# A change to a kernel

A Trainium2 kernel in raw Bass. Each change is traced through the code before it is run; then its result is given, and at the end why.

## The inputs

From the reference program:

~~~python
D_MODEL = 1024
BATCH = 1
SEQ = 1024
DEPTH = 1
HEAD_A = 64
N_HEADS_A = 8
C_A = N_HEADS_A * HEAD_A
R_DECAY = 64
R_ICLR = 64
R_VRES = 32
GN_EPS = HEAD_A * 1e-5
C_B = 512
CONV_W = 3
C_C = 512
POOL_WINDOWS = (2, 4, 8, 16)
N_POOL_GROUPS = 4
G_C = C_C // N_POOL_GROUPS
N_BRANCH = 3
BRANCH_W = 512
NORM_EPS = 1e-6
N_RWKV_IN = 4 * C_A + R_DECAY + R_ICLR
N_CONV_IN = 4 * C_B
N_POOL_IN = 2 * C_C
N_GATE_IN = N_BRANCH * D_MODEL
N_IN = N_RWKV_IN + N_CONV_IN + N_POOL_IN + N_GATE_IN
HEAD_DIM = 64
ATTN_HEADS = 8
ATTN_KV_HEADS = 2
ATTN_GROUP = ATTN_HEADS // ATTN_KV_HEADS
RET_HEADS = 8
ATTN_WIDTH = ATTN_HEADS * HEAD_DIM
KV_WIDTH = ATTN_KV_HEADS * HEAD_DIM
RET_WIDTH = RET_HEADS * HEAD_DIM
MIX_WIDTH = ATTN_WIDTH + RET_WIDTH
IN_PROJ = ATTN_WIDTH + 2 * KV_WIDTH + 4 * RET_WIDTH
WINDOW = 128
BLOCK = 128
RET_CHUNK = 128
ROPE_THETA = 10000.0
D_FF = -(-8 * D_MODEL // (3 * 256)) * 256
EPS = 1e-6
NEG_INF = -1e30
_drawn_inputs = setup_inputs
def setup_inputs(seed=0):
    out = dict(first_inputs(seed))
    for name, value in second_inputs(seed + 1).items():
        if name != "x":
            out[name + "_2"] = value
    return out
def setup_inputs(seed=0):
    import zlib
    import numpy as np
    out = dict(_drawn_inputs(seed))
    spreads = {}
    factors = {'rwkv_w_up': 8.0,
     'rwkv_a0': 3.438,
     'rwkv_gn_b': 6.503,
     'attn_norm_w_2': 4.329,
     'q_norm_w_2': 8.0,
     'k_norm_w_2': 8.0,
     'attn_sink_2': 8.0,
     'ret_norm_w_2': 8.0,
     'ffn_norm_w_2': 5.326}
    for name, (base, spread) in spreads.items():
        noise = np.random.default_rng([zlib.crc32(name.encode()), seed]).standard_normal(out[name].shape)
        drawn = base * np.exp(spread * noise) if base else spread * noise
        out[name] = __import__('jax').numpy.asarray(drawn.astype(out[name].dtype))
    for name, factor in factors.items():
        out[name] = (out[name] * factor).astype(out[name].dtype)
    return out
~~~

## The kernel

This version passes the check below. Parts that the changes do not touch are left out, as marked.

~~~python
from contextlib import ExitStack
import numpy as np
import concourse.bass as bass
from concourse import mybir
F32 = mybir.dt.float32
F32R = mybir.dt.float32r
ALU = mybir.AluOpType
ACT = mybir.ActivationFunctionType
AX = mybir.AxisListType
# ... lines 10 to 16 stand in the diff
KAPPA = float(np.exp(-0.5))
EPS = 1e-6
GN_EPS = 64 * 1e-5
PAR = {}
_n = 0
for _name, _w in (("mu", 17), ("w0", 4), ("a0", 4), ("k_k", 4), ("k_a", 4), ("r_k", 4),
                  ("gn_w", 4), ("gn_b", 4), ("conv_w", 12), ("pool_s", 4), ("qn", 1), ("kn", 1),
                  ("rn", 4), ("lf_p", 4), ("lb_p", 4), ("lf_r", 8), ("lb_r", 8), ("sink", 8)):
    PAR[_name] = (_n, _n + _w)
    _n += _w
# ... lines 27 to 33 stand in the diff
CSE = {}
_n = 0
for _name, _w in (("amask", 384), ("reln", 128), ("relm", 128), ("rampf", 128), ("rampb", 128),
                  ("colz", 1), ("colm", 1)):
# ... lines 38 to 42 left out
class Program:
# ... lines 44 to 49 left out
        self.clock = {e: 0.0 for e in self.queue}
        self.ends = {}
        self.n_ops = 0
    def expected(self, waits):
        return max([self.ends[t] for t in flat(waits)], default=0.0)
    def op(self, eng, fn, waits=(), sig=True, key=None, inc=1, ns=100.0, after=None):
        start = max(self.clock[eng], self.expected(waits) + (SEEN_BY_PE if eng == "pe" else 0.0))
        self.clock[eng] = start + ns
        need = {}
        for t in flat(waits):
            s, v = t
            if self.met[eng].get(s, 0) < v:
                self.met[eng][s] = need[s] = v
        tok = None
        if sig:
            key = key or eng
            self.count[key] = self.count.get(key, 0) + inc
            if key not in self.sems:
                self.sems[key] = self.ctx.enter_context(self.nc.semaphore("s_" + key))
            tok = (key, self.count[key])
            self.ends[tok] = start + ns + (SEEN[eng] if after is None else after)
        self.n_ops += 1
        self.queue[eng].append((sorted(need.items()), fn, (key, inc) if sig else None))
        return tok
# ... lines 74 to 91 left out
        P = Program(nc, ctx)
# ... lines 93 to 109 left out
def emit(nc, P, ctx, D, upto):
    def size(ap):
        return int(np.prod(ap.shape[1:]))
    def vec_ns(eng, n):
        return n / 0.96 + 70 if eng == "dve" else n * 2.15 + 150
    def mm(out, lhsT, rhs, start, stop, w=(), sig=False):
        n = size(rhs)
        if rhs.dtype == F32R:
            ns = max(107.0, n / 2.4) + 3
        elif size(lhsT) <= 64:
            ns = 28 + n / 1.2
        else:
            ns = n / 0.6 + 5 if n >= 128 else 172.0 if n > 16 else 200.0
        return P.op("pe", lambda e: e.matmul(out, lhsT, rhs, start=start, stop=stop,
                                             skip_group_check=True), w, sig, ns=ns)
    def tr(out, in_, ident, w=(), sig=False):
        return P.op("pe", lambda e: e.transpose(out, in_, ident), w, sig, ns=110)
    def act(out, in_, func, w=(), sig=True, **kw):
        ns = size(out) / 1.2 + 100 + 95 * sum(not isinstance(kw.get(q, 0.0), float) for q in ("scale", "bias", "accum_out"))
        return P.op("act", lambda e: e.activation(out, in_, func, **kw), w, sig, ns=ns)
    def tt(out, a, b, op, w=(), sig=True, eng="dve"):
        ns = vec_ns(eng, size(out)) if op != ALU.pow else 300 + 165.0 * size(out)
        return P.op(eng, lambda e: e.tensor_tensor(out, a, b, op), w, sig, ns=ns)
    def ts(out, a, s1, s2, op0, op1=None, w=(), sig=True, eng="dve"):
        ns = vec_ns(eng, size(out))
        if op1 is None:
            return P.op(eng, lambda e: e.tensor_scalar(out, a, s1, None, op0), w, sig, ns=ns)
        return P.op(eng, lambda e: e.tensor_scalar(out, a, s1, s2, op0, op1), w, sig, ns=ns)
    def stt(out, a, s, b, op0, op1, w=(), sig=True):
        return P.op("dve", lambda e: e.scalar_tensor_tensor(out, a, s, b, op0, op1), w, sig,
                    ns=vec_ns("dve", size(out)) + 60 * (not isinstance(s, float)))
    def reduce(out, a, w=(), sig=True):
        return P.op("dve", lambda e: e.tensor_reduce(out, a, AX.X, ALU.add), w, sig, ns=vec_ns("dve", size(a)))
    def cp(out, a, w=(), sig=True, eng="dve"):
        return P.op(eng, lambda e: e.tensor_copy(out, a), w, sig, ns=vec_ns(eng, size(out) * (1.5 if eng == "pool" else 1)))
    def memset(ap, v, w=(), sig=True, eng="dve"):
        return P.op(eng, lambda e: e.memset(ap, v), w, sig, ns=vec_ns(eng, size(ap)))
    dram_writes = []
    def dma(out, in_, key, w=(), eng="sp", wr=False):
        n = int(np.prod(out.shape)) * 4
        t = P.op(eng, lambda e: e.dma_start(out, in_), w, True, key, 16, ns=475, after=2000 + n / 180)
        if wr:
            dram_writes.append(t)
        return t
    def bcast(ap, n, axis):
        return widen(ap.unsqueeze(axis), axis, n)
# ... lines 156 to 161 left out
    B0, BW, B1 = base, base + 65536, base + 65536 + 2048 * (NRAW + 2 * NSPL)
    class Bump:
        def __init__(self, lo, hi):
            self.at, self.hi = lo, hi
        def __call__(self, name, shape, dt=F32):
            n = int(np.prod(shape[1:])) * 4
            t = nc.alloc_sbuf_tensor_at(name, shape, dt, offset=self.at)
            self.at += n + (-n) % 32
            assert self.at <= self.hi, (name, self.at, self.hi)
            return t
# ... lines 172 to 180 left out
    par = mc("par", [128, NPAR])
    drv = mc("drv", [128, 40])
    expo = mc("expo", [128, 16])
    m1_small = mc("m1_small", [128, 32])
# ... lines 185 to 190 stand in the diff
    def p_(name, i=0):
        return par[:, PAR[name][0] + i:PAR[name][0] + i + 1]
    ident = c_("ident")
# ... lines 194 to 197 left out
    tok = {}
    sb_free = [None] * 4
    sb_busy = [False] * 4
    def bank_get():
        i = min((P.expected(sb_free[i]), i) for i in range(4) if not sb_busy[i])[1] if not all(sb_busy) else None
        if i is None:
            return None
        sb_busy[i] = True
        return i, SB[i], sb_free[i]
    def bank_put(i, t):
        sb_free[i] = t
        sb_busy[i] = False
    def get_bank(res, *need):
        yield need
        while True:
            b = bank_get()
            if b is not None:
                break
            yield
        res.append(b)
        yield b[2]
    def wait_for(key):
        while key not in tok:
            yield
    def wait_while(f):
        while f():
            yield
    def wait_u(key, u):
        if u >= 0:
# ... lines 227 to 237 stand in the diff
                except StopIteration:
                    sides.remove(g)
# ... lines 240 to 242 left out
                    break
        if idle:
# ... lines 245 to 251 stand in the diff
    def drain():
        while sides:
# ... lines 254 to 260 left out
    def w_dma(upto_n):
        while wdma_n[0] < min(upto_n, len(wlist)):
            n = wdma_n[0]
            src = wlist[n]
            free = wtok[n - NRAW] if n >= NRAW else None
# ... lines 266 to 301 left out
        for ti, (KTs, _) in enumerate(tiles):
# ... lines 303 to 316 left out
        for ti, n, q, k, part in order:
# ... lines 318 to 360 left out
    for kind, p in order1:
# ... lines 362 to 367 left out
    for n, kind, d in order_br:
        if kind == "g":
            wlist += [wtile(w_in, k0, 4, GB + n * 1024 + d * 128) for k0 in (0, 4)]
        else:
# ... lines 372 to 378 stand in the diff
        for k0 in (0, 4):
            wlist.append(wtile2(w_in2, k0, j, j + 4) if kind == "aq" else wtile(w_in2, k0, 4, col2[kind] + j * 128))
# ... lines 381 to 411 left out
    t_cst = [dma(cst[:, idc[0]:idc[1]], D["cst"][:, idc[0]:idc[1]], "cst")]
# ... lines 413 to 416 left out
    t_par, t_wup, t_pw, t_pf = [], [], [], []
# ... lines 418 to 427 left out
        t1 = act(xj[:], xs[i % NXS][:], ACT.Square, [x_tok[i], xj_tok[0]], accum_out=ss[:, i:i + 1])
        xj_tok[0] = t1
        t2 = rstd_chain(ss[:, 8 + i:9 + i], ss[:, i:i + 1], t1, 1.0 / 1024, EPS)
        t3 = stt(xn[i % NXN][:], xs[i % NXS][:], ss[:, 8 + i:9 + i], g_row[:], ALU.mult, ALU.mult,
                 [t2, t_g, xn_free[i % NXN], x_tok[i]])
# ... lines 433 to 436 left out
        b, bank, fr = bank_get()
# ... lines 438 to 442 left out
        src = bank.rearrange("p (k t) -> p k t", k=4)
# ... lines 444 to 450 left out
        return None if any(t is None for t in toks) else toks
    def h_rdy(k, t0, t1):
        return ready([h_tok.get((i, k // 4)) for i in range(t0 // 128, t1 // 128)])
    a_done, t_init, t_drv = [], [], []
# ... lines 455 to 481 left out
    def pr(name):
        return par[:, PAR[name][0]:PAR[name][1]]
# ... lines 484 to 488 left out
    m1 = Bump(B2, end)
# ... lines 490 to 495 left out
    BK = m1("BK", [128, 8, 2, 64])
    assert m1.at >= B2 + 0
    m1.at = max(m1.at, phA_top)
# ... lines 499 to 502 left out
    RAV = m1("RAV", [128, 16, 3, 64])
    Cc = m1("Cc", [128, 512])
    Ee = m1("Ee", [128, 8, 65])
    ta_ = m1("ta_", [128, 512])
# ... lines 507 to 512 stand in the diff
    Ntmp = m1("Ntmp", [32, 256])
    X11t = m1("X11t", [32, 16, 32])
    X22c = m1("X22c", [32, 16, 32])
    V1 = m1("V1", [32, 512])
    Nt = nc.alloc_sbuf_tensor_at("Nt", [32, 32, 32], F32, offset=m1.at - 4096)
# ... lines 518 to 523 stand in the diff
    rsx = kp
# ... lines 525 to 538 stand in the diff
        sb_busy[2] = sb_busy[3] = True
        tok["init"] = t_init
    kr_free = {"k": None, "r": None, "v": None, "twad": None}
    def shift_evac(kind, p, dst):
        mucol = {"r": 0, "k": 4, "v": 8, "wdad": 16}[kind] + p
        def gen(i, done):
# ... lines 545 to 548 left out
            elif kind != "wdad":
                yield from wait_u("prep", 2 * p - 1)
            src = DP[i]
# ... lines 552 to 573 left out
    def prep(p, hf):
        u = 2 * p + hf
        sl = slice(hf * HT, hf * HT + HT)
# ... lines 577 to 586 left out
        i, bk, fr = r.pop()
# ... lines 588 to 596 left out
        i, bk, fr = r.pop()
        t2 = mm(bk, wup[64:128, p * 128:(p + 1) * 128], twad[64:128, sl], True, True, [fr], True)
        t_e = act(Ee[:, :, 1:65], c3, ACT.Exp, [t, prev, t_init])
# ... lines 600 to 605 left out
        i, bk, fr = r.pop()
# ... lines 607 to 614 left out
        i, bk, fr = r.pop()
        for j in range(4):
            t3 = tr(bk[:, j * 128:(j + 1) * 128], rsx[:, j * 128:(j + 1) * 128], ident, [fr, t], j == 3)
# ... lines 618 to 625 left out
        t_b = stt(bk3, bk3, 0.5, ei3, ALU.mult, ALU.mult, [t, t_i])
        t_a = stt(RAV[:, cs, 1, :], kkn[:].rearrange("p (c t) -> p c t", c=8), -1.0, Ee[:, :, 0:64],
# ... lines 628 to 630 left out
        t_k = tt(BK[:, :, 1, :], kp[:].rearrange("p (c t) -> p c t", c=8), ei3, ALU.mult, [t_kp])
        kr_free["k"] = t_kp
        yield from wait_for(("r", p))
        zprev = tok.get(("Z", u - 2))
        t_rk = stt(rk[:], rb[:, sl], p_("r_k", p), kp[:], ALU.mult, ALU.mult, [tok["r", p], t_kp])
# ... lines 636 to 644 stand in the diff
        t_bv = tt(BV[u % 2][:].rearrange("p (c t) -> p c t", c=8), bk.rearrange("p (c t) -> p c t", c=8),
# ... lines 646 to 652 stand in the diff
        na = NA[u % 2]
        yield from wait_for(("prep", u))
# ... lines 655 to 658 left out
        for h in range(2):
            hr = slice(64 * h, 64 * h + 64)
# ... lines 661 to 699 left out
        t2 = cp(Nt[0:16], Nn[0:16].rearrange("p s t -> p t s"), [t, tok.get(("inv", u - 1)), tok.get(("mg", u - 1))], eng="dve")
# ... lines 701 to 713 left out
    def stage(p, hf):
# ... lines 715 to 717 left out
        yield from wait_for(("prep", u))
# ... lines 719 to 753 left out
        i, bk, fr = r.pop()
# ... lines 755 to 767 left out
        i, bk, fr = r.pop()
# ... lines 769 to 777 left out
        i, bk, fr = r.pop()
# ... lines 779 to 786 left out
        xs_ = 64 - 64 * (u % 2)
# ... lines 788 to 835 left out
        xs_ = 64 - 64 * (u % 2)
# ... lines 837 to 866 left out
        t2 = act(Yy[:], Yt[:], ACT.Square, [t, st["yy_free"]])
        yield t2
        t2 = reduce(sm[:, 8:16], Yy[:].rearrange("p (a f) -> p a f", a=8), [t2])
        t2 = ts(sm[:, 8:16], sm[:, 8:16], 1.0 / 64, 4096 * GN_EPS, ALU.mult, ALU.add, [t2])
        t2 = tt(sm[:, 8:16], sm[:, 8:16], expo[:, 0:8], ALU.pow, [t2], eng="pool")
        yield t2
        t2 = tt(Yt[:].rearrange("p (a f) -> p a f", a=8), Yt[:].rearrange("p (a f) -> p a f", a=8),
                bcast(sm[:, 8:16], 64, 2), ALU.mult, [t2])
        r = []
        yield from get_bank(r, t2)
        i, bk, fr = r.pop()
# ... lines 878 to 881 left out
        t4 = act(Yy[:], bk, ACT.Identity, [t3], scale=p_("gn_w", p), bias=p_("gn_b", p))
        bank_put(i, t4)
        t5 = tt(Yy[:], Yy[:], BV[u % 2][:], ALU.add, [t4])
        tok["GN", u] = t5
        sl = slice(hf * HT, hf * HT + HT)
# ... lines 887 to 1005 left out
    R1, R2 = B2, B2 + 65536
# ... lines 1007 to 1021 left out
    small = m3("small", [128, 128])
    R4 = m3.at
    w1_done = []
    def w1_end():
        for key in [("GN", 7), ("chain", 7), ("Z", 7), ("de", 7), ("ypre", 3, 1)] + [(k, p) for k in ("yb", "yc", "z") for p in range(4)]:
            yield from wait_for(key)
# ... lines 1028 to 1095 left out
    m6 = Bump(R2 + 32768, R2 + 40960)
    cosT = m6("cosT", [128, T])
    sinT = m6("sinT", [128, T])
# ... lines 1099 to 1105 stand in the diff
    def e_init():
        t_cse.append(dma(cse[:], D["cse"], "cse", [w1_done]))
# ... lines 1108 to 1114 stand in the diff
        yield from wait_for("ya")
        t_cos.append(dma(cosT[:], D["cos"], "cos", [tok["ya"]]))
# ... lines 1117 to 1122 left out
    for kind in ("cc", "cu", "cb", "cz"):
        evs1[kind] = lambda p, kind=kind: conv_evac(kind, p)
    for kind in ("pu", "pz"):
# ... lines 1126 to 1128 left out
    for kind, p in order1[2:]:
# ... lines 1130 to 1137 left out
    for n, kind, d in order_br:
# ... lines 1139 to 1223 left out
        t2 = act(junk[:], xo[j][:], ACT.Square, [t1, bfree["junk"], dep], accum_out=ss2[:, 16 + i:17 + i])
        bfree["junk"] = t2
        t2 = rstd_chain(ss2[:, 24 + i:25 + i], ss2[:, 16 + i:17 + i], t2, 1.0 / 1024, EPS)
        yield t2
        t3 = stt(xr[j][:], xo[j][:], ss2[:, 24 + i:25 + i], g_n[0][:], ALU.mult, ALU.mult, [t2, g_n[1], dep])
# ... lines 1229 to 1235 left out
    d_done = []
# ... lines 1237 to 1247 left out
        return
    m5 = Bump(R1, R2)
# ... lines 1250 to 1279 stand in the diff
        yield from get_bank(r, t_sq)
        i, bk, fr = r.pop()
        for j in range(8):
            t = mm(bk[:, 2 * j:2 * j + 2], rot[:, j * 128:(j + 1) * 128], sel2, True, True, [fr, t_sq], j == 7)
        yield t
# ... lines 1285 to 1291 stand in the diff
            yield from get_bank(r, t)
            i, bk, fr = r.pop()
# ... lines 1294 to 1297 left out
            sl = slice(hf * HT, hf * HT + HT)
            t3 = stt(buf[:, sl], buf[:, sl], wcol, bk, ALU.mult, ALU.mult, [t2, w_tok])
            bank_put(i, t3)
# ... lines 1301 to 1322 stand in the diff
        for g in range(2):
            yield from get_bank(r, t_buf)
            i, bk, fr = r.pop()
            for j in range(4):
                t = tr(bk[:, j * 128:(j + 1) * 128], buf[:, (4 * g + j) * 128:(4 * g + j + 1) * 128], ident,
                       [fr, t_buf], j == 3)
            yield t
            t2 = act(dst[:, 4 * g:4 * g + 4, :], bk.rearrange("p (c f) -> p c f", c=4), ACT.Copy, [t, free])
            bank_put(i, t2)
            out.append(t2)
        res.append(out)
# ... lines 1334 to 1414 stand in the diff
            r = []
            yield from get_bank(r, tn[h])
            bi, bk, fr = r.pop()
# ... lines 1418 to 1434 left out
        bi, bk, fr = pvb[j, g]
# ... lines 1436 to 1447 left out
    def pv_evac(j, g, pv):
        yield pv
# ... lines 1450 to 1458 stand in the diff
        bank_put(bi, t2)
# ... lines 1460 to 1475 stand in the diff
                g, free = (cosT, sinT)[p - 1], [tok[kind, 3] for kind in ("rq", "rk", "aq")]
            yield tok["ret_o", p]
            t1 = act(g[:], DP[i], ACT.Tanh, [done, free], scale=0.5)
            t2 = stt(g[:], g[:], 1.0, DP[i], ALU.add, ALU.mult, [t1])
            dp_free[i] = t2
# ... lines 1481 to 1487 stand in the diff
        def gen(i, done):
            buf, name = (qr, "qr") if kind == "rq" else (kr, "kr")
            yield done
            yield from wait_u("ret_s", p - 1)
# ... lines 1492 to 1510 stand in the diff
    def ret_stream():
        for p in range(4):
            yield from ret_pair(p)
    rt = {"o": [d_done]}
    def ret_pair(p):
# ... lines 1516 to 1541 stand in the diff
            for j in range(4):
                c = 4 * g + j
                t = tr(bk[:, j * 128:(j + 1) * 128], k[:, c * 128:(c + 1) * 128], ident, [fr, tok["rk", p]], j == 3)
            yield t
# ... lines 1546 to 1588 stand in the diff
                hr = slice(64 * h, 64 * h + 64)
                yield from get_bank(r, tok["rq", p])
                i, bk, fr = r.pop()
                for j in range(4):
                    cc = slice((4 * g + j) * 128, (4 * g + j + 1) * 128)
# ... lines 1594 to 1631 stand in the diff
    w2_tok = {}
    def w2_stream():
        for kh in range(2):
            yield from wait_while(lambda: n_last + 2 * kh + 1 not in wused)
            free = [wused[n_last + 2 * kh], wused[n_last + 2 * kh + 1]]
# ... lines 1637 to 1643 left out
            for k in range(4 * kh, 4 * kh + 4):
                yield tl[k]
# ... lines 1646 to 1652 stand in the diff
    dense([([4, 4], evs2[kind](j)) for kind, j in order2[:2]], Hhi, Hlo, n_rdy, AFTER)
    for kind, j in order2[2:-2]:
# ... lines 1655 to 1757 left out
def constants():
    c = np.zeros((128, NCST), np.float32)
    i = np.arange(128)
    def put(name, a):
        c[:, CST[name][0]:CST[name][1]] = a
    put("ident", np.eye(128))
# ... lines 1764 to 1770 stand in the diff
        win = 2 << p
        n = win - 1
# ... lines 1773 to 1792 left out
def lay_out(inputs):
    I = {k: np.ascontiguousarray(v) for k, v in inputs.items() if np.asarray(v).size}
    par = np.zeros((128, NPAR), np.float32)
    def put(name, a):
        par[:, PAR[name][0]:PAR[name][1]] = a
# ... lines 1798 to 1808 left out
    put("kn", np.tile(I["k_norm_w_2"].reshape(64, 1), (2, 1)))
# ... lines 1810 to 1815 left out
    put("sink", np.tile(I["attn_sink_2"].reshape(8), (128, 1)))
    c, pf, e, cos, sin = constants()
    A = {"cst": c, "pfix": pf, "cse": e, "cos": cos.astype(np.float32), "sin": sin.astype(np.float32), "par": par,
# ... lines 1819 to 1823 left out
def kernel(**inputs):
# ... lines 1825 to 1828 left out
    for name, a in lay_out(inputs).items():
        a = np.ascontiguousarray(a)
        arrays[f"in_{name}_dram"] = a
        D[name] = nc.dram_tensor(f"in_{name}_dram", a.shape, mybir.dt.from_np(a.dtype), kind="ExternalInput").ap()
# ... lines 1833 to 1836 left out
~~~

## The check

Each version is built for the chip and then run in the instruction-level simulator with its race detector on. The run must end, and the outputs must be finite and agree with the reference within bounds. A version can fail by a data race, a semaphore race, a deadlock, NaN or inf, wrong values, a read of memory that it has not written, or a refusal by the build. The simulator fills memory that was never written with NaN and refuses most reads of bytes that still belong to an earlier tile.

## Change 1, to the kernel above

~~~diff
--- before.py
+++ after.py
@@ -10,7 +10,8 @@
 T = 1024
 HT = 512
 FILL1 = (6, 6, 6, 10)
-MARGIN = 0.0
+ORDER2 = ("aq", "rk", "rv", "rq")
+MARGIN = {1: 0.0, 2: 50.0}
 NXS, NXN = 5, 3
 NRAW, NSPL = 3, 4
 WARM = 16
@@ -27,7 +28,7 @@
 NPAR = _n
 CST = {}
 _n = 0
-for _name, _w in (("ident", 128), ("bones", 128), ("maskA", 128), ("rst", 512), ("sel2", 2)):
+for _name, _w in (("ident", 128), ("sel2", 8), ("bones", 128), ("maskA", 128), ("rst", 512), ("pad", 8)):
     CST[_name] = (_n, _n + _w)
     _n += _w
 NCST = _n
@@ -185,6 +186,7 @@
     B2 = mc.at
     PS = ctx.enter_context(nc.psum_tensor("PS", [128, 4096], F32))
     DP = [PS[:, 0:1024], PS[:, 1024:2048]]
+    LO, HI = slice(0, 64), slice(64, 128)
     SB = [PS[:, 2048 + 512 * i:2560 + 512 * i] for i in range(4)]
     def c_(name):
         return cst[:, CST[name][0]:CST[name][1]]
@@ -227,11 +229,12 @@
             yield from wait_for((key, u))
     sides = []
     held = {}
+    margin = [MARGIN[1]]
     def slot(idle=False):
         n_ops = P.n_ops
         for g in list(sides):
             for _ in range(8):
-                if P.expected(held.get(g)) + MARGIN > P.clock["pe"]:
+                if P.expected(held.get(g)) + margin[0] > P.clock["pe"]:
                     break
                 try:
                     held[g] = next(g)
@@ -245,7 +248,7 @@
             wait_n[0] += 1
             assert wait_n[0] < 20000, "stuck"
             ahead = [P.expected(held[g]) for g in sides if held.get(g) is not None]
-            ahead = [t + MARGIN for t in ahead if t + MARGIN > P.clock["pe"]]
+            ahead = [t + margin[0] for t in ahead if t + margin[0] > P.clock["pe"]]
             if P.n_ops == n_ops:
                 P.clock["pe"] = min(ahead) if ahead else P.clock["pe"] + 200
     wait_n = [0]
@@ -372,7 +375,7 @@
             wlist.append(wtile(w_br[n], 0, 4, d * 128))
     order2 = [("ak", 0), ("av", 0)]
     for p in range(4):
-        order2 += [("aq", p), ("rk", p), ("rv", p), ("rq", p)]
+        order2 += [(kind, p) for kind in ORDER2]
     order2 += [("rg", p) for p in range(4)]
     col2 = {"ak": 512, "av": 640, "rq": 768, "rk": 1280, "rv": 1792, "rg": 2304}
     for kind, j in order2[:-2]:
@@ -507,6 +510,8 @@
     kkn = m1("kkn", [128, 512])
     kp = m1("kp", [128, 512])
     rk = m1("rk", [128, 512])
+    kkn_r = nc.alloc_sbuf_tensor_at("kkn_r", [128, 512], F32R, offset=m1.at - 6144)
+    rk_r = nc.alloc_sbuf_tensor_at("rk_r", [128, 512], F32R, offset=m1.at - 2048)
     BV = [m1(f"BV{i}", [128, 512]) for i in range(2)]
     Tt = m1("Tt", [64, 16, 64])
     Nn = m1("Nn", [32, 32, 32])
@@ -518,6 +523,7 @@
     Xs = [m1(f"Xs{i}", [128, 2, 64]) for i in range(2)]
     Yy = m1("Yy", [128, 512])
     Yt = m1("Yt", [128, 512])
+    bones_r = m1("bones_r", [128, 128], F32R)
     sm = m1("sm", [128, 16])
     ECs = [m1(f"EC{i}", [64, 2, 8]) for i in range(2)]
     rsb = m1("rsb", [128, 8])
@@ -525,14 +531,14 @@
     cu = m1("cu", [128, T + 16])
     cy = m1("cy", [128, T])
     cz = m1("cz", [128, T])
-    bones, maskA, sel2, rst = c_("bones"), c_("maskA"), c_("sel2"), c_("rst")
+    bones, maskA, sel2, rst = c_("bones"), c_("maskA"), c_("sel2")[:, 0:2], c_("rst")
     def init_w1():
         init_drv()
         t_init.extend([memset(Ee[:, :, 0:1], 1.0),
                        memset(cu[:, 0:16], 0.0),
                        memset(WU[64:128, :, :, 0:64], 0.0, [a_done]),
                        memset(Tt[32:64, :, 0:32], 0.0),
-                       memset(Xs[0][0:64], 0.0)])
+                       memset(Xs[0][0:64], 0.0), act(bones_r[:], bones, ACT.Copy, [t_cst])])
         for hh in range(2):
             t_init.extend([cp(Xs[i][64:128, hh, :], cst[64:128, CST["ident"][0] + 64:CST["ident"][0] + 128], [t_cst])
                            for i in range(2)])
@@ -636,9 +642,12 @@
         t_r = tt(RAV[:, cs, 0, :], rb[:, sl].rearrange("p (c t) -> p c t", c=8), Ee[:, :, 1:65], ALU.mult,
                  [t_e, zprev])
         kr_free["r"] = t_r
-        yield from get_bank(r, t_rk)
+        t_hi = act(kkn_r[:], rk[:], ACT.Copy, [t_rk, t_a])
+        t_lo = tt(rk_r[:], rk[:], kkn[:], ALU.subtract, [t_hi])
+        yield from get_bank(r, t_lo)
         i, bk, fr = r.pop()
-        t = mm(bk, bones, rk[:], True, True, [fr, t_rk], True)
+        mm(bk, bones_r[:], kkn_r[:], True, False, [fr, t_hi, t_init])
+        t = mm(bk, bones_r[:], rk_r[:], False, True, [t_lo], True)
         yield from wait_for(("v", p))
         yield from wait_u("GN", u - 2)
         yield [t, tok["v", p]]
@@ -646,7 +655,7 @@
                   RAV[:, cs, 2, :], ALU.mult, [t, tok["v", p], tok.get(("GN", u - 2))])
         bank_put(i, t_bv)
         kr_free["wdad"] = None
-        tok["prep", u] = [t_b, t_a, t_k, t_r, t_bv, t_e, t_rk]
+        tok["prep", u] = [t_b, t_a, t_k, t_r, t_bv, t_e]
     def invert(p, hf):
         u = 2 * p + hf
         cb = hf * 8
@@ -1099,7 +1108,7 @@
     def e_(name):
         return cse[:, CSE[name][0]:CSE[name][1]]
     lfp, lbp, lfr, lbr = small[:, 0:4], small[:, 4:8], small[:, 8:16], small[:, 16:24]
-    gfp, gbp, zf, zbk = small[:, 24:28], small[:, 28:32], small[:, 32:40], small[:, 40:48]
+    gfb, zf, zbk = small[:, 24:32], small[:, 32:40], small[:, 40:48]
     qn8 = small[:, 48:49]
     st2, mxs = small[:, 64:80], small[:, 80:104]
     t_cos, t_sin, t_cse, t_ld, t_g2, t_z = [], [], [], [], [], []
@@ -1108,7 +1117,7 @@
         for dst, name in ((lfp, "lf_p"), (lbp, "lb_p"), (lfr, "lf_r"), (lbr, "lb_r")):
             t_ld.append(stt(dst, pr(name), -1.0, pr(name), ALU.mult, ALU.min, [w1_done, t_par]))
         t_ld.append(ts(qn8, p_("qn"), 0.125, None, ALU.mult))
-        t_g2.extend([act(gfp, lfp, ACT.Exp, [t_ld], scale=128.0), act(gbp, lbp, ACT.Exp, scale=128.0)])
+        t_g2.extend([act(gfb[hr], l_[hr], ACT.Exp, [t_ld], scale=128.0) for hr, l_ in ((LO, lfr), (HI, lbr))])
         yield t_cse
         tz = [ts(zf, lfr, e_("colz"), None, ALU.mult, None, [t_ld, t_cse]), ts(zbk, lbr, e_("colm"), None, ALU.mult)]
         t_z.extend([act(zf, zf, ACT.Exp, [tz]), act(zbk, zbk, ACT.Exp, [tz])])
@@ -1250,30 +1259,31 @@
     YMhi = m5("YMhi", [128, 8, T], F32R)
     YMlo = m5("YMlo", [128, 8, T], F32R)
     m6 = Bump(R2, R2 + 32768)
-    kT = m6("kT", [128, T])
+    kk = [m6("kk0", [128, T], F32R), nc.alloc_sbuf_tensor_at("kk1", [128, T], F32R, offset=R1 + 12288)]
+    klo = nc.alloc_sbuf_tensor_at("klo", [128, T], F32R, offset=R1 + 32768 + 12288)
     vtk = m6("vtk", [128, 8, 128])
-    qb = [m6(f"qb{i}", [128, T]) for i in range(2)]
-    smx = [m6(f"smx{i}", [128, 2, 384]) for i in range(2)]
+    qs = m6("qs", [128, 2, T], F32R)
+    qb = [nc.alloc_sbuf_tensor_at(f"qb{i}", [128, T], F32, offset=m6.at - 8192 + 4096 * i) for i in range(2)]
+    smx = [m6(f"smx{i}", [128, 2, 388]) for i in range(2)]
+    smx.append(nc.alloc_sbuf_tensor_at("smx2", [128, 2, 388], F32, offset=B1 + 4 * CST["bones"][0]))
+    assert CST["bones"][0] + 776 <= NCST
     vrt = m6("vrt", [128, 8, 128])
     kr = m6("kr", [128, T])
-    kxf = m6("kxf", [128, 4, 128])
+    xif, xib = m6("xif", [128, 128]), m6("xib", [128, 128])
     m6 = Bump(R2 + 40960, R3)
     rot = m6("rot", [128, T])
-    kxb = m6("kxb", [128, 4, 128])
-    inn = [nc.alloc_sbuf_tensor_at("inn0", [128, 512], F32, offset=B1 + 4 * CST["rst"][0]), m6("inn1", [128, 512])]
+    kx = m6("kx", [128, 4, 2, 128])
+    inn = [nc.alloc_sbuf_tensor_at(f"inn{i}", [128, 512], F32, offset=m6.at - 4096 + 2048 * i) for i in range(2)]
     Dm = Bump(R4, end)("Dm", [128, 2, 128])
-    xif, xib = Dm[:, 0, :], Dm[:, 1, :]
     ro = [nc.alloc_sbuf_tensor_at(f"ro{p}", [128, T], F32, offset=R1 + 16384 + 4096 * p) for p in range(4)]
-    m7 = Bump(R1 + 32768 + 12288, R2)
+    m7 = Bump(R1 + 32768 + 16384, R2)
+    qx = m7("qx", [128, 2, T])
+    ST = m7("ST", [128, 8, 2, 64])
     qr = m7("qr", [128, T])
-    qxf = m7("qxf", [128, T])
-    qxb = m7("qxb", [128, T])
-    STf = m7("STf", [128, 8, 128])
-    STb = m7("STb", [128, 8, 128])
     def n_rdy(k, t0, t1):
         return ready([n_tok.get((i, k // 4)) for i in range(t0 // 128, t1 // 128)])
-    bf = {"qb": [d_done, d_done], "rot": d_done, "vb": d_done, "kr": d_done, "qr": d_done, "vrt": d_done, "kT": d_done, "vtk": d_done,
-          "smx": [d_done, d_done]}
+    bf = {"rot": d_done, "vb": d_done, "kr": d_done, "qr": d_done, "vrt": d_done, "vtk": d_done, "smx": [d_done] * 3, "rot2": d_done}
+    ro_free = {0: d_done}
     def head_norm(buf, t_buf, wcol, w_tok, res):
         t_sq = act(rot[:], buf[:], ACT.Square, [t_buf, bf["rot"]])
         r = []
@@ -1285,7 +1295,7 @@
         t = ts(st2, bk[:, 0:16], 1.0 / 64, EPS, ALU.mult, ALU.add, [t, bf.get("st2")])
         bank_put(i, t)
         t = tt(st2, st2, expo[:, 0:16], ALU.pow, [t], eng="pool")
-        t = cp(rot[:].rearrange("p (a f) -> p a f", a=16), bcast(st2, 64, 2), [t], eng="pool")
+        t = act(rot[:].rearrange("p (a f) -> p a f", a=16), bcast(st2, 64, 2), ACT.Copy, [t])
         bf["st2"] = t
         outs = []
         for hf in range(2):
@@ -1301,22 +1311,22 @@
             outs.append(t3)
         bf["rot"] = t2
         res.append(outs)
-    def rope(buf, t_buf, res):
+    def rope(buf, t_buf, res, tmp=rot, key="rot"):
         ds = []
         for a, b in ((0, 32), (32, 0), (64, 96), (96, 64)):
-            ds.append(dma(rot[a:a + 32, :], buf[b:b + 32, :], "rot", [t_buf, bf["rot"]]))
+            ds.append(dma(tmp[a:a + 32, :], buf[b:b + 32, :], key, [t_buf, bf[key]]))
         yield ds[-1]
-        t1 = tt(rot[:], rot[:], sinT[:], ALU.mult, [ds[-1], t_sin], eng="pool")
+        t1 = tt(tmp[:], tmp[:], sinT[:], ALU.mult, [ds[-1], t_sin], eng="pool")
         t2 = tt(buf[:], buf[:], cosT[:], ALU.mult, [ds[-1], t_cos])
         yield [t1, t2]
-        t3 = tt(buf[:], buf[:], rot[:], ALU.add, [t1, t2])
-        bf["rot"] = t3
+        t3 = tt(buf[:], buf[:], tmp[:], ALU.add, [t1, t2])
+        bf[key] = t3
         res.append(t3)
-    lock = [False]
-    def take_lock():
-        while lock[0]:
+    lock = {"rot": False, "rot2": False}
+    def take_lock(key="rot"):
+        while lock[key]:
             yield
-        lock[0] = True
+        lock[key] = True
     def transposed(buf, t_buf, dst, free, res, extra=None):
         out = []
         r = []
@@ -1334,81 +1344,99 @@
         res.append(t)
     def ak_evac(i, done):
         yield done
-        t = act(kT[:], DP[i], ACT.Copy, [done, bf["kT"]])
+        raw = ro[1]
+        t = act(raw[:], DP[i], ACT.Copy, [done, d_done])
         dp_free[i] = t
         r = []
         yield from take_lock()
-        yield from head_norm(kT, t, p_("kn"), t_par, r)
-        yield from rope(kT, r.pop(), r)
-        lock[0] = False
-        tok["ak"] = r.pop()
+        yield from head_norm(raw, t, p_("kn"), t_par, r)
+        yield from rope(raw, r.pop(), r)
+        lock["rot"] = False
+        t = r.pop()
+        out = []
+        for h, (hr, other) in enumerate(((LO, HI), (HI, LO))):
+            t1 = act(kk[h][hr], raw[hr], ACT.Copy, [t, d_done])
+            t2 = tt(klo[hr], raw[hr], kk[h][hr].bitcast(F32), ALU.subtract, [t1, d_done])
+            out += [t1, t2, cp(kk[h][other], kk[h][hr], [t1])]
+        tok["ak"] = ro_free[1] = out
     def av_evac(i, done):
         yield done
-        t = act(ro[3][:], DP[i], ACT.Copy, [done, d_done])
+        t = act(ro[2][:], DP[i], ACT.Copy, [done, d_done])
         dp_free[i] = t
         r = []
-        yield from transposed(ro[3], t, vtk, bf["vtk"], r)
-        bf["vb"] = r.pop()
+        yield from transposed(ro[2], t, vtk, bf["vtk"], r)
+        ro_free[2] = r.pop()
         tok["av"] = r.pop()
     def aq_evac(j):
+        raw = ro[3]
         def gen(i, done):
-            s = j % 2
             yield done
-            yield from wait_u("attn", j - 2)
-            t = act(qb[s][:], DP[i], ACT.Copy, [done, bf["qb"][s]])
+            yield from wait_u("aq", j - 1)
+            t = act(raw[:], DP[i], ACT.Copy, [done, d_done, tok.get(("aq", j - 1))])
             dp_free[i] = t
             r = []
             yield from take_lock()
-            yield from head_norm(qb[s], t, qn8, t_ld, r)
-            yield from rope(qb[s], r.pop(), r)
-            lock[0] = False
-            tok["aq", j] = r.pop()
+            yield from head_norm(raw, t, qn8, t_ld, r)
+            yield from rope(raw, r.pop(), r)
+            lock["rot"] = False
+            t = r.pop()
+            for g in range(2):
+                sl = slice(g * HT, g * HT + HT)
+                free = [d_done]
+                for b in range(4 * g, 4 * g + 4):
+                    if j:
+                        yield from wait_for(("qk", j - 1, b))
+                        free.append(tok["qk", j - 1, b])
+                yield [t, free]
+                t1 = [act(qs[hr, h, sl], raw[hr, sl], ACT.Copy, [t, free]) for h, hr in enumerate((LO, HI))]
+                t2 = [tt(qs[other, h, sl], raw[hr, sl], qs[hr, h, sl].bitcast(F32), ALU.subtract, [t1[h], free])
+                      for h, (hr, other) in enumerate(((LO, HI), (HI, LO)))]
+                tok["aq", j, g] = [t1, t2]
+            tok["aq", j] = ro_free[3] = [tok["aq", j, 0], tok["aq", j, 1]]
         return gen
     pvb = {}
+    next_block = [0]
     def attn_gen(par):
-        for j in range(4):
-            for b in range(par, 8, 2):
-                yield from attn_block(j, b, par)
+        while next_block[0] < 32:
+            n = next_block[0]
+            next_block[0] += 1
+            yield from attn_block(n // 8, n % 8, par)
     def attn_block(j, b, par):
         yield from wait_for("ak")
         yield from wait_for("av")
-        yield from wait_for(("aq", j))
-        yield [tok["ak"], tok["aq", j]]
+        yield from wait_for(("aq", j, b // 4))
+        yield [tok["ak"], tok["aq", j, b // 4]]
         k0, k1 = max(0, (b - 1) * 128), min(T, (b + 2) * 128)
         nk = k1 - k0
         mk = e_("amask")[:, k0 - (b - 1) * 128:k0 - (b - 1) * 128 + nk]
-        q = qb[j % 2]
         sx = smx[par]
-        c0 = mxs[:, 12 * par:12 * par + 12]
-        mx, nm, es, su = c0[:, 0:2], c0[:, 2:4], c0[:, 4:6], c0[:, 6:8]
-        yield from wait_while(lambda: sum(sb_busy) > 2)
-        bks = [bank_get(), bank_get()]
-        yield [b_[2] for b_ in bks]
-        ts_ = []
-        for h in range(2):
-            hr = slice(64 * h, 64 * h + 64)
-            ts_.append(mm(bks[h][1][:, 0:nk], q[hr, b * 128:(b + 1) * 128], kT[hr, k0:k1], True, True,
-                          [bks[h][2], tok["ak"], tok["aq", j]], True))
-        tok["qk", j, b] = ts_
-        yield ts_
-        t1 = []
-        for h in range(2):
-            t = P.op("dve", lambda e, h=h: e.tensor_tensor_reduce(sx[:, h, 0:nk], bks[h][1][:, 0:nk], mk, 1.0, -3.0e38, ALU.add,
-                                                                ALU.max, mx[:, h:h + 1]),
-                     [ts_[h], t_cse, bf["smx"][par]], ns=vec_ns("dve", nk))
-            bank_put(bks[h][0], t)
+        c0 = mxs[:, 8 * par:8 * par + 8]
+        mx, nm, su = c0[:, 0:2], c0[:, 2:4], c0[:, 4:6]
+        bq = slice(b * 128, (b + 1) * 128)
+        sk = pr("sink")[:, j:j + 5:4]
+        t_sk = cp(sx[:, :, nk:nk + 1], sk.unsqueeze(2), [t_par, bf["smx"][par]], eng="pool")
+        ts_, t1, r = [], [], []
+        for h, hr in enumerate((LO, HI)):
+            yield from get_bank(r)
+            bi, bk, fr = r.pop()
+            mm(bk[:, 0:nk], qs[:, h, bq], kk[h][:, k0:k1], True, False, [fr, tok["ak"], tok["aq", j, b // 4]])
+            t = mm(bk[:, 0:nk], qs[hr, h, bq], klo[hr, k0:k1], False, True, sig=True)
+            ts_.append(t)
+            if h == 1:
+                tok["qk", j, b] = ts_
+            yield t
+            t = P.op("dve", lambda e, h=h, bk=bk: e.tensor_tensor_reduce(
+                sx[:, h, 0:nk], bk[:, 0:nk], mk, 1.0, sk[:, h:h + 1], ALU.add, ALU.max, mx[:, h:h + 1]),
+                [t, t_cse, t_par, bf["smx"][par]], ns=vec_ns("dve", nk))
+            bank_put(bi, t)
             t1.append(t)
-        sk = pr("sink")[:, j:j + 5:4]
-        t = tt(mx, mx, sk, ALU.max, [t1, t_par])
-        t_nm = ts(nm, mx, -1.0, None, ALU.mult, None, [t])
-        t_es = tt(es, sk, mx, ALU.subtract, [t])
-        te = [act(sx[:, h, 0:nk], sx[:, h, 0:nk], ACT.Exp, [t_nm], bias=nm[:, h:h + 1], accum_out=su[:, h:h + 1])
+        t_nm = ts(nm, mx, -1.0, None, ALU.mult, None, [t1])
+        te = [act(sx[:, h, 0:nk + 1], sx[:, h, 0:nk + 1], ACT.Exp, [t_nm, t_sk], bias=nm[:, h:h + 1], accum_out=su[:, h:h + 1])
               for h in range(2)]
-        te.append(act(es, es, ACT.Exp, [t_es]))
         yield te
-        t = tt(su, su, es, ALU.add, [te])
-        t = P.op("dve", lambda e: e.reciprocal(su, su), [t])
-        tn = [ts(sx[:, h, 0:nk], sx[:, h, 0:nk], su[:, h:h + 1], None, ALU.mult, None, [t]) for h in range(2)]
+        t = P.op("dve", lambda e: e.reciprocal(su, su), [te])
+        tn = [ts(sx[:, 0, 0:nk], sx[:, 0, 0:nk], su[:, 0:1], None, ALU.mult, None, [t]),
+              act(sx[:, 1, 0:nk], sx[:, 1, 0:nk], ACT.Copy, [t], scale=su[:, 1:2])]
         nb = nk // 128
         tp = []
         for h in range(2):
@@ -1450,9 +1478,10 @@
         bi, bk, fr = pvb[j, g]
         dep = d_done
         if j == 3:
-            yield from wait_for(("ret_s", 3))
-            yield bf["qr"]
-            dep = [d_done, bf["qr"]]
+            for b in range(8 if g else 5):
+                yield from wait_for(("qk", 3, b))
+            dep = [d_done, [tok["qk", 3, b] for b in range(8 if g else 5)]]
+            yield dep
         sl = slice(g * HT, g * HT + HT)
         t1 = act(YMhi[:, j, sl], bk, ACT.Copy, [pv, dep])
         t2 = tt(YMlo[:, j, sl], bk, YMhi[:, j, sl].bitcast(F32), ALU.subtract, [t1, dep])
@@ -1460,16 +1489,15 @@
         tok["ym", j, g] = [t1, t2]
         if g == 1:
             yield from wait_for(("ym", j, 0))
-            qk = [tok["qk", j, bb] for bb in range(8)]
-            bf["qb"][j % 2] = qk
-            tok["attn", j] = [qk, tok["ym", j, 0], tok["ym", j, 1]]
+            tok["attn", j] = [tok["ym", j, 0], tok["ym", j, 1]]
     def rg_evac(p):
         def gen(i, done):
             yield done
             yield from wait_for(("ret_o", p))
             if p in (0, 3):
-                yield from wait_for(("attn", 2 + p // 3))
-                g, free = qb[p // 3], bf["qb"][p // 3]
+                for b in range(8):
+                    yield from wait_for(("qk", 3, b))
+                g, free = qb[p // 3], [tok["qk", 3, b] for b in range(8)]
             else:
                 for kind in ("rq", "rk"):
                     yield from wait_for((kind, 3))
@@ -1481,7 +1509,7 @@
             t3 = stt(g[:], g[:], 0.5, ro[p][:], ALU.mult, ALU.mult, [t2, tok["ret_o", p]])
             yield from wait_for(("ret_v", 3))
             t4 = act(YMhi[:, 4 + p, :], g[:], ACT.Copy, [t3])
-            t5 = tt(YMlo[:, 4 + p, :], g[:], YMhi[:, 4 + p, :].bitcast(F32), ALU.subtract, [t4, rt["o"]])
+            t5 = tt(YMlo[:, 4 + p, :], g[:], YMhi[:, 4 + p, :].bitcast(F32), ALU.subtract, [t4, rt["o"], bf["qr"]])
             tok["ym", 4 + p, 0] = tok["ym", 4 + p, 1] = [t4, t5]
         return gen
     def rq_evac(kind, p):
@@ -1492,19 +1520,22 @@
             t = act(buf[:], DP[i], ACT.Copy, [done, bf[name], d_done], scale=1.0 if kind == "rq" else 0.125)
             dp_free[i] = t
             r = []
-            yield from take_lock()
-            yield from rope(buf, t, r)
-            lock[0] = False
+            yield from take_lock("rot2")
+            yield from wait_u("ret_v", p - 1)
+            bf["rot2"] = [bf["rot2"], rt["o"], ro_free[p] if p < 3 else None]
+            yield from rope(buf, t, r, ro[p] if p < 3 else qx[:, 1, :], "rot2")
+            lock["rot2"] = False
             tok[kind, p] = r.pop()
         return gen
     def rv_evac(p):
         def gen(i, done):
             yield done
             yield from wait_u("ret_v", p - 1)
-            t = act(ro[p][:], DP[i], ACT.Copy, [done, d_done, bf["vb"]])
+            buf = qx[:, 0, :]
+            t = act(buf, DP[i], ACT.Copy, [done, d_done, rt["o"]])
             dp_free[i] = t
             r = []
-            yield from transposed(ro[p], t, vrt, bf["vrt"], r)
+            yield from transposed(buf, t, vrt, bf["vrt"], r)
             bf["vb"] = r.pop()
             tok["rv", p] = r.pop()
         return gen
@@ -1516,26 +1547,26 @@
         q, k = qr, kr
         r = []
         prev = rt["o"]
-        yield from wait_for(("rq", p))
-        t_xi = [act(xif, e_("rampf"), ACT.Exp, [t_ld, t_cse, prev], scale=lfp[:, p:p + 1]),
-                act(xib, e_("rampb"), ACT.Exp, [t_ld, t_cse], scale=lbp[:, p:p + 1])]
-        yield tok["rq", p]
-        t_qx = [tt(qxf[:].rearrange("p (c t) -> p c t", c=8), q[:].rearrange("p (c t) -> p c t", c=8),
-                   bcast(xif, 8, 1), ALU.mult, [t_xi, tok["rq", p], prev]),
-                tt(qxb[:].rearrange("p (c t) -> p c t", c=8), q[:].rearrange("p (c t) -> p c t", c=8),
-                   bcast(xib, 8, 1), ALU.mult, [t_xi, tok["rq", p], prev], eng="pool")]
+        yield from wait_for(("rk", p))
+        yield from wait_for(("rv", p))
+        t_xi = [act(xif[:], e_("rampf"), ACT.Exp, [t_ld, t_cse, prev], scale=lfp[:, p:p + 1]),
+                act(xib[:], e_("rampb"), ACT.Exp, [t_ld, t_cse], scale=lbp[:, p:p + 1])]
         t_d = []
         for h in range(2):
             hh = 2 * p + h
-            t = ts(Dm[:, h, :], e_("reln"), lfr[:, hh:hh + 1], None, ALU.mult, None, [t_qx, t_ld])
+            t = ts(Dm[:, h, :], e_("reln"), lfr[:, hh:hh + 1], None, ALU.mult, None, [prev, t_ld])
             t = stt(Dm[:, h, :], e_("relm"), lbr[:, hh:hh + 1], Dm[:, h, :], ALU.mult, ALU.add, [t])
             t_d.append(act(Dm[:, h, :], Dm[:, h, :], ACT.Exp, [t]))
-        yield from wait_for(("rk", p))
-        yield from wait_for(("rv", p))
-        z0 = [memset(STf[:, 0, :], 0.0, [prev]), memset(STb[:, 7, :], 0.0, [prev])]
+        z0 = [memset(ST[LO, 0, :, :], 0.0, [prev]), memset(ST[HI, 7, :, :], 0.0, [prev])]
         kx_free = [prev]
-        prevf = z0
-        t_kv = {}
+        t_kv = None
+        last = {(rows.start, h): z0 for rows in (LO, HI) for h in range(2)}
+        def step(rows, src, j, c0, c1, w):
+            for h in range(2):
+                last[rows.start, h] = stt(ST[rows, c1, h, :], ST[rows, c0, h, :], gfb[rows, 2 * p + h:2 * p + h + 1],
+                                          ST[rows, c1, h, :] if src is None else
+                                          src[rows, j * 128 + 64 * h:j * 128 + 64 * h + 64], ALU.mult, ALU.add,
+                                          [w, last[rows.start, h], t_g2])
         for g in range(2):
             yield from get_bank(r, tok["rk", p])
             i, bk, fr = r.pop()
@@ -1546,43 +1577,44 @@
             b4 = bk.rearrange("p (c h d) -> p c h d", c=4, h=2)
             def zeta(z):
                 return widen(widen(z[:, 2 * p:2 * p + 2].unsqueeze(1).unsqueeze(3), 1, 4), 3, 64)
-            t1 = tt(kxf[:].rearrange("p c (h d) -> p c h d", h=2), b4, zeta(zf), ALU.mult, [t, t_z, kx_free])
-            t2 = tt(kxb[:].rearrange("p c (h d) -> p c h d", h=2), b4, zeta(zbk), ALU.mult, [t, t_z, kx_free])
-            bank_put(i, [t1, t2])
-            kx_free = []
-            for d_, kx, t_k in ((0, kxf, t1), (1, kxb, t2)):
-                yield from get_bank(r, t_k, tok["rv", p])
-                i, bk, fr = r.pop()
-                for j in range(4):
-                    t = mm(bk[:, j * 128:(j + 1) * 128], kx[:, j, :], vrt[:, 4 * g + j, :], True, True,
-                           [fr, t_k, tok["rv", p]], j == 3)
-                kx_free.append(t)
-                yield t
-                if d_ == 0:
-                    for j in range(4):
-                        c = 4 * g + j
-                        if c < 7:
-                            prevf = stt(STf[:, c + 1, :], STf[:, c, :], gfp[:, p:p + 1], bk[:, j * 128:(j + 1) * 128],
-                                        ALU.mult, ALU.add, [t, prevf, t_g2])
-                    bank_put(i, [prevf])
-                else:
-                    if g == 0:
-                        t_kv[0] = act(inn[0][:], bk, ACT.Copy, [t, prev])
-                        bank_put(i, t_kv[0])
-                    else:
-                        prevb = z0
-                        for j in range(3, -1, -1):
-                            c = 4 * g + j
-                            prevb = stt(STb[:, c - 1, :], STb[:, c, :], gbp[:, p:p + 1], bk[:, j * 128:(j + 1) * 128],
-                                        ALU.mult, ALU.add, [t, prevb, t_g2])
-                        bank_put(i, prevb)
-                        for c in range(3, 0, -1):
-                            prevb = stt(STb[:, c - 1, :], STb[:, c, :], gbp[:, p:p + 1], inn[0][:, c * 128:(c + 1) * 128],
-                                        ALU.mult, ALU.add, [prevb, t_kv[0]])
-        t_sf = tt(STf[:], STf[:], bcast(bones, 8, 1), ALU.mult, [prevf])
-        t_sb = tt(STb[:], STb[:], bcast(bones, 8, 1), ALU.mult, [prevb], eng="pool")
+            t_k = [tt(kx[:, :, :, 64 * d_:64 * d_ + 64], b4, zeta(z), ALU.mult, [t, t_z, kx_free])
+                   for d_, z in enumerate((zf, zbk))]
+            bank_put(i, t_k)
+            yield from get_bank(r, t_k, tok["rv", p])
+            i, bk, fr = r.pop()
+            for j in range(4):
+                for h in range(2):
+                    for rows in (LO, HI):
+                        t = mm(bk[rows, j * 128 + 64 * h:j * 128 + 64 * h + 64], kx[:, j, h, rows],
+                               vrt[:, 4 * g + j, 64 * h:64 * h + 64], True, True, [fr, t_k, tok["rv", p]],
+                               j == 3 and h == 1 and rows is HI)
+            kx_free = [t]
+            yield t
+            if g == 0:
+                t_kv = act(ST[HI, 0:3, :, :], bk[HI, 128:512].rearrange("p (c h d) -> p c h d", c=3, h=2), ACT.Copy, [t, prev])
+            for j in range(4):
+                if 4 * g + j < 7:
+                    step(LO, bk, j, 4 * g + j, 4 * g + j + 1, t)
+                if g == 1:
+                    step(HI, bk, 3 - j, 7 - j, 6 - j, t)
+                yield list(last.values())
+            bank_put(i, [list(last.values()), t_kv])
+        for c in range(3, 0, -1):
+            step(HI, None, c, c, c - 1, t_kv)
+            yield list(last.values())
+        t_st = list(last.values())
+        yield from wait_for(("rq", p))
+        yield tok["rq", p]
+        def scaled(rows, h, xi, eng):
+            return tt(qx[rows, h, :].rearrange("p (c t) -> p c t", c=8),
+                      q[64 * h:64 * h + 64, :].rearrange("p (c t) -> p c t", c=8),
+                      bcast(xi[64 * h:64 * h + 64], 8, 1), ALU.mult, [t_xi, tok["rq", p], tok["rv", p], bf["vb"], prev], eng=eng)
+        t_qx = [scaled(LO, 0, xif, "pool")]
+        for rows, h, xi in ((HI, 1, xib), (HI, 0, xib), (LO, 1, xif)):
+            t_qx.append(scaled(rows, h, xi, "dve"))
+            yield t_qx[-1]
         o_done = []
-        o_pe = prevb
+        o_pe = t_st
         for g in range(2):
             ti = []
             for h in range(2):
@@ -1594,38 +1626,37 @@
                     t = mm(bk[:, j * 128:(j + 1) * 128], k[hr, cc], q[hr, cc], True, True, [fr, tok["rq", p]], j == 3)
                 yield t
                 t2 = tt(inn[h][:].rearrange("p (c n) -> p c n", c=4), bk.rearrange("p (c n) -> p c n", c=4),
-                        bcast(Dm[:, h, :], 4, 1), ALU.mult, [t, t_d, o_pe])
+                        bcast(Dm[:, h, :], 4, 1), ALU.mult, [t, t_d, o_pe, kx_free])
                 bank_put(i, t2)
                 ti.append(t2)
                 if g == 1 and h == 1:
                     bf["qr"] = [t, t_qx]
                     bf["kr"] = t
                     tok["ret_s", p] = t
-            yield from get_bank(r, ti, t_sf, t_sb, t_qx)
+            yield from get_bank(r, ti, t_st, t_qx)
             bi, ob, fr = r.pop()
             for j in range(4):
                 c = 4 * g + j
-                oc = ob[:, j * 128:(j + 1) * 128]
-                xs_ = slice(c * 128, (c + 1) * 128)
-                mm(oc, STf[:, c, :], qxf[:, xs_], True, False, [fr, t_sf, t_qx])
-                mm(oc, STb[:, c, :], qxb[:, xs_], False, False, [t_sb])
+                for h, rows in enumerate((LO, HI)):
+                    mm(ob[rows, j * 128:(j + 1) * 128], ST[:, c, h, :], qx[:, h, c * 128:(c + 1) * 128], True, False,
+                       [fr, t_st, t_qx])
                 for h in range(2):
                     o_pe = mm(ob[64 * h:64 * h + 64, j * 128:(j + 1) * 128], vrt[:, c, 64 * h:64 * h + 64],
                               inn[h][:, j * 128:(j + 1) * 128], False, True, [ti], sig=(j == 3 and h == 1))
             yield o_pe
             sl = slice(g * HT, g * HT + HT)
-            t = act(ro[p][:, sl], ob, ACT.Copy, [o_pe, bf["vb"]])
+            t = act(ro[p][:, sl], ob, ACT.Copy, [o_pe, ro_free[p]])
             bank_put(bi, t)
             o_done.append(t)
         bf["vrt"] = o_pe
-        rt["o"] = [o_pe, t_sf, t_sb, o_done]
+        rt["o"] = [o_pe, o_done]
         tok["ret_v", p] = o_pe
         sides.append(ret_norm(p, o_done))
     def ret_norm(p, o_done):
         r = []
         yield from take_lock()
         yield from head_norm(ro[p], o_done, p_("rn", p), t_par, r)
-        lock[0] = False
+        lock["rot"] = False
         tok["ret_o", p] = [r.pop(), rt["o"]]
     w_out2 = D["w_out_2"][0]
     HloF = nc.alloc_sbuf_tensor_at("HloF", [128, 8, T], F32, offset=B0 + 32768)
@@ -1646,7 +1677,8 @@
                 t1 = act(Hhi[:, k, :], HloF[:, k, :], ACT.Copy, [tl[k], free])
                 t2 = tt(Hlo[:, k, :], HloF[:, k, :], Hhi[:, k, :].bitcast(F32), ALU.subtract, [t1])
                 w2_tok[k] = (t1, t2)
-    sides += [attn_gen(0), attn_gen(1), ret_stream()]
+    margin[0] = MARGIN[2]
+    sides += [ret_stream(), attn_gen(0), attn_gen(1), attn_gen(2)]
     evs2 = {"ak": lambda j: ak_evac, "av": lambda j: av_evac, "aq": aq_evac, "rg": rg_evac,
             "rq": lambda p: rq_evac("rq", p), "rk": lambda p: rq_evac("rk", p), "rv": rv_evac}
     AFTER = [[(0, 512)], [(512, 768)], [(768, 1024)]]
@@ -1764,7 +1796,7 @@
     put("bones", (i[:, None] // 64 == i[None, :] // 64))
     s, t = i[:, None] % 64, i[None, :] % 64
     put("maskA", np.where(i[None, :] < 64, s <= t, s < t))
-    put("sel2", (i[:, None] // 64 == np.arange(2)[None, :]))
+    put("sel2", (i[:, None] // 64 == np.arange(8)[None, :]))
     put("rst", np.broadcast_to(np.arange(512)[None, :] % 64 != 0, (128, 512)))
     pf = np.zeros((128, 4, 15), np.float32)
     for p in range(4):
~~~

### Trace

1. Hunks in order.
- `ORDER2` and `MARGIN` become emission parameters.
- `CST` becomes ident 0..128, sel2 128..136, bones 136..264, maskA 264..392, rst 392..904, pad 904..912.
- `LO`/`HI` and `margin` are added.
- `kkn_r`/`rk_r` alias `kkn`/`rk`. `bones_r` is added and filled in `init_w1`.
- The `rk` bones product becomes two F32R matmuls.
- `gfb` replaces `gfp`/`gbp`.
- Phase 2 memory is redrawn: `kk`, `klo`, `qs`, `qb`, three `smx`, `kx`, `inn`, `qx`, `ST`.
- `head_norm` broadcasts on ACT. `rope` takes `tmp`/`key`, and there are two locks.
- `ak`, `av` and `aq` stage in `ro[1]`, `ro[2]` and `ro[3]`.
- Attention has three generators, a sink column and one score bank at a time.
- `pv_evac`, `rg_evac`, `rq_evac`, `rv_evac` get new waits. Retention keeps both directions in one `ST`.

2. Does `kkn_r` hit its buffer? After `kkn`, `kp`, `rk` (2048 bytes each), `m1.at - 6144` is `kkn` and `m1.at - 2048` is `rk`. `t_hi = act(kkn_r[:], rk[:], ..., [t_rk, t_a])` overwrites `kkn` after its reader `t_a`. `t_lo` waits `t_hi`, then overwrites `rk`. The second matmul waits `t_lo`. `t_bv` runs on DVE after waiting for that matmul, so later DVE writes follow both PE reads. The first write of `kkn` in the next `prep` is left out. Dropping `t_rk` from `tok["prep", u]` loses nothing, because `t_bv` follows it.

3. Who writes `bones_r`? `act(bones_r[:], bones, ACT.Copy, [t_cst])` does, and its token sits in `t_init`, which the first matmul waits for. It is allocated after `m1.at = max(m1.at, phA_top)`, so it needs no `a_done`. The values 0 and 1 are exact, and both matmul operands are F32R. The growth is 512 bytes and the total cannot be formed.

4. Does `smx2` overlay anything live? 136 + 776 = 912 = `NCST`, so the assert holds. It spans bones to pad and leaves ident and sel2. Its first write waits `d_done`. `bones_r`'s read and the masks belong to the first phase, and the masking by `bones` in retention is gone.

5. Space in the first `m6`: 4096 + 4096 + 8192 + 2·3104 + 4096 + 4096 + 1024 = 31808, under 32768. The second holds `rot` 4096 + `kx` 4096, the old total of 8192. `m7`: 8192 + 4096 + 4096 = 16384, exactly from +49152 to `R2`. `qb0`/`qb1` cover `qs[:, 0]`/`qs[:, 1]`. `inn` covers `kx`, and its write waits `kx_free`; the next pair's `kx` waits `prev`, which holds `o_pe`.

6. Score arithmetic. For h=0, `qs[LO,0]` is q high, `qs[HI,0]` is q low, and `kk[0]` holds k high in both halves. K=128 gives qh·kh + ql·kh, and `qs[hr,h]` with `klo[hr]` adds qh·kl. For h=1 the halves swap. The cross-partition subtractions read two inputs at the same start partition. `start=True` then `False` in one bank accumulates properly.

7. Can `YMhi[:, 3]` overwrite `kk1`, or `YMlo[:, 3]` overwrite `klo`, too early? Columns 0..511 are read by b = 0..4 (b=4 has k0 = 384; b=5 has k0 = 512). `range(8 if g else 5)` waits for exactly those. The `qs` rewrite per half waits `("qk", j-1, b)` for its four blocks.

8. Softmax. Block b=0 has nk = 256 with the sink at column 256; a middle block has nk = 384 with the sink at 384, under 388. `t_sk` waits `bf["smx"][par]`, and the exponent waits `t_nm, t_sk`. The accumulated sum includes the sink. `sk[:, h:h+1]` seeds the maximum as a [128,1] pointer scalar. The Trainium skill describes such scalars for the Vector engine, but not this builder argument, so a refusal stays possible. `mxs` holds 24 columns, three times 8.

9. Retention recurrence. `kx[:, j, h, rows]` is forward in columns 0..63 and backward in 64..127, so `bk[LO]` is forward KV and `bk[HI]` backward. Forward at g=0, j=0 writes `ST[LO,1]`; at g=1, j=2 it writes `ST[LO,7]`; j=3 stops at `< 7`. Backward at g=1, j=0 reads bank chunk 3 (KV 7) and state 7 and writes 6; j=3 writes 3. `t_kv` puts KV 1..3 into slots 0..2, and `step(HI, None, c, c, c-1)` for c = 3, 2, 1 uses them. `gfb` has the matching decay on each half.

10. At g=0 ACT reads `bk[HI, 128:512]` while DVE steps on `bk[LO]`. Is that a bank conflict? The PSUM page of the Trainium skill says that different quadrants of one bank may be accessed together, measured clean. Partitions 64..127 and 0..63 share none. `bank_put(i, [list(last.values()), t_kv])` carries both readers.

11. Written bits in `ob`: for each j the LO and HI starts clear only their own quadrants, then the matching accumulation follows on the same columns. Clearing bits of earlier columns is harmless, as those are complete.

12. Do `qx` uses collide? `rv_evac` writes `qx[:,0]` after `ret_v` p-1 with `rt["o"]`. `scaled` waits `tok["rv"]` and `bf["vb"]`. For p=3 rope uses `qx[:,1]`; `bf["rot2"]` includes `rt["o"]` read after `wait_u("ret_v", p - 1)`, and `scaled` waits `tok["rq", p]`.

13. Can lock `rot2` deadlock? `rk p` takes it and waits `ret_v` p-1. Before that it waits `ret_s` p-1, which is set after `tok["rq", p-1]`, so the pair p-1 needs no more ropes. This closes. The four rope DMAs on one semaphore are awaited at the full count, and the next four wait `bf[key]`.

14. `ro` reuse. Rope in `ro[1]`/`ro[2]` waits `ro_free[p]`, set by the `ak`/`av` evacuations. `ro[3]` is weaker: the pair 3 output waits whatever `ro_free[3]` then holds, and no line of `ret_pair` waits for `("aq", 3)`. The `aq 3` evacuation waits for `qk` of j=2. It stands before `rk`, `rv`, `rq` 3 in the order, and pair 3 also needs those three projections, `ret_v 2` and its whole recurrence first. Emission is fixed by the clock model; the order is favourable but not proved.

15. Bank starvation? Each score bank is returned before the next is requested. The j=3, g=0 accumulator waits for `qk` up to b=4 while (3,1) may hold another, so two banks remain for scores. The middle of `attn_block` is left out.

16. `head_norm`'s ACT broadcast waits the pool power; the PE read of `rot` precedes it through the `ts`. `rg_evac` 0 and 3 wait all eight `qk` before overwriting `qs`, and `YMlo` writes wait `rt["o"]` and `bf["qr"]`.

17. No certain fault was met. The leftovers are the `ro[3]` ordering (a possible race) and the pointer seed of the reduce (a possible refusal). The riskiest new access that closes fully is the `YMhi`/`YMlo[:, 3]` write over `kk1`/`klo`, closed by `range(8 if g else 5)`. The forecast is a pass.

Verdict before the run: it passes the check (chance of passing: 76 in 100).

### Result

The version read memory that it had not written, or went out of bounds.

~~~text
RuntimeError: Attempt to read data for sbuf tensor kkn_90 (id: 47) accessed memory that's potentially conflicting with
  - kkn_r_93 (line 513, 
~~~

## Trying a fix

The message, cut after "(line 513,", says that a read through tensor `kkn_90` touched bytes conflicting with `kkn_r_93`. `kkn_r` is allocated at `m1.at - 6144`; `kkn`, `kp` and `rk` are 2048 bytes each, so it covers exactly `kkn`. In `prep`, `t_hi` writes `kkn_r[:]`, and the bytes then belong to that tensor. The added line `t_lo = tt(rk_r[:], rk[:], kkn[:], ALU.subtract, [t_hi])` reads them back under the old name. Step 2 of the trace checked the order of these accesses, not the name. The repair must read the high part through its writer's tensor, as F32. The `bitcast(F32)` form already serves `YMhi`, `kk` and `qs`. A separate buffer would cost 2048 bytes whose room cannot be formed. Of the other printed aliases, `rk_r`, `qb`, `inn` and `smx2` are read by the name last written.

~~~diff
--- before.py
+++ after.py
@@ -644,5 +644,5 @@
         kr_free["r"] = t_r
         t_hi = act(kkn_r[:], rk[:], ACT.Copy, [t_rk, t_a])
-        t_lo = tt(rk_r[:], rk[:], kkn[:], ALU.subtract, [t_hi])
+        t_lo = tt(rk_r[:], rk[:], kkn_r[:].bitcast(F32), ALU.subtract, [t_hi])
         yield from get_bank(r, t_lo)
         i, bk, fr = r.pop()
~~~

`t_lo` now reads the same bytes through the tensor that `t_hi` wrote, after its token, so the refusal goes and the difference keeps its value. No space, wait or semaphore changes. `rk_r` still overwrites `rk` element by element in one instruction, which reads `rk` under its own name. The risk lies in faults that this early stop may have hidden: the next write of `kkn`, the reuse of `ro[3]`, and the many redrawn buffers of the second phase. Chance of passing: 70 in 100.

The patched version passed the check.

The run confirms that the subtraction may read the high part as `kkn_r[:].bitcast(F32)`, and that no fault which this check finds stood behind the first; the patched version was not run on a chip. The instruction reads the same bytes after the same wait, so the patch quiets the ownership check and changes nothing in the program's work. It gives up no part of the change.

## Why change 1 failed

The deciding rule is that the check gives bytes to the tensor that wrote them last and refuses most reads under an earlier name. It comes from the message and the stated check. Before the change `prep` had no second tensor over `kkn`, and its bones product took `rk[:]` directly.

By the code, both versions fetch the same bits as F32, the rounded high part that the split needs, so only the checker objects. The failing version on a chip was not run.

The trace in hindsight. Step 2 missed the fault. What it says of the offset and the order holds, but it tested only these ("overwrites `kkn` after its reader `t_a`") and never looked at the third operand of `t_lo`, `kkn[:]`, a second reader of those bytes after the write. The changed code elsewhere reads such a value through its writer: `kk[h][hr].bitcast(F32)`, `qs[hr, h, sl].bitcast(F32)`. Comparing these with `kkn[:]` would have shown the fault before the run.

Step 17 is false where it says that no certain fault was met, and so is its forecast of a pass. The possible refusal of step 8, the pointer seed `sk[:, h:h+1]`, stands unchanged in the patched version, so the builder accepts it. The `ro[3]` ordering doubt of step 14 also stands there. It did not fail in that run, and the patched version was not run on a chip. The column sum of step 4 and the byte sums of step 5 recount correctly.

To carry over. When a change lays a second tensor over the bytes of a live one, follow every read after the alias is written and check that it uses the writer's name, with a bitcast where the dtype differs. Correct waits do not satisfy a checker that tracks which tensor owns the bytes.
